# A change to a kernel

A Trainium2 kernel in raw Bass. Each change is traced through the code before it is run; then its result is given, and at the end why.

## The inputs

From the reference program:

~~~python
D_MODEL = 1024
BATCH = 1
SEQ = 1024
DEPTH = 1
DEC_BATCH = 8
DEC_SEQ = 1
PAST_LEN = 8192
PAGE_SIZE = 128
D_MIX = 2 * D_MODEL
D_LRU = D_MIX // 2
D_SSD = D_MIX - D_LRU
LRU_HEADS = 16
LRU_BS = D_LRU // LRU_HEADS
LRU_C = 8.0
SSD_HEAD_DIM = 64
SSD_HEADS = D_SSD // SSD_HEAD_DIM
SSD_GROUPS = 2
SSD_STATE = 128
SSD_CHUNK = 128
D_XBC = D_SSD + 2 * SSD_GROUPS * SSD_STATE
CONV_W = 4
D_FF = 256 * ((8 * D_MODEL // 3 + 255) // 256)
D_IN = 2 * D_LRU + D_SSD + D_XBC + SSD_HEADS
EPS = 1e-6
kernel_name = "hymba_rglru_ssd_macaron_step"
~~~

The reference program's inputs, by name, type and shape:

~~~text
x_prompt: float32 [1, 1024, 1024]
x_sample: float32 [8, 1, 1024]
state_lru_conv: float32 [1, 8, 3, 1024]
state_lru_h: float32 [1, 8, 1024]
state_ssd_conv: float32 [1, 8, 3, 1536]
state_ssd_h: float32 [1, 8, 16, 64, 128]
ffn1_norm: float32 [1, 1024]
ffn1_w_gate: float32 [1, 1024, 2816]
ffn1_w_up: float32 [1, 1024, 2816]
ffn1_w_down: float32 [1, 2816, 1024]
mix_norm: float32 [1, 1024]
w_in: float32 [1, 1024, 4624]
lru_conv_w: float32 [1, 4, 1024]
lru_conv_b: float32 [1, 1024]
lru_gate_a_w: float32 [1, 16, 64, 64]
lru_gate_a_b: float32 [1, 1024]
lru_gate_x_w: float32 [1, 16, 64, 64]
lru_gate_x_b: float32 [1, 1024]
lru_lambda: float32 [1, 1024]
lru_out_norm: float32 [1, 1024]
ssd_conv_w: float32 [1, 4, 1536]
ssd_conv_b: float32 [1, 1536]
ssd_dt_bias: float32 [1, 16]
ssd_a_log: float32 [1, 16]
ssd_d: float32 [1, 16]
ssd_norm: float32 [1, 1024]
w_out: float32 [1, 2048, 1024]
ffn2_norm: float32 [1, 1024]
ffn2_w_gate: float32 [1, 1024, 2816]
ffn2_w_up: float32 [1, 1024, 2816]
ffn2_w_down: float32 [1, 2816, 1024]
final_norm: float32 [1024]
~~~

## The kernel

This version passes the check below. Parts that the changes do not touch are left out, as marked.

~~~python
from contextlib import ExitStack
import concourse.bass as bass
from concourse import mybir
F32 = mybir.dt.float32
F32R = mybir.dt.float32r
ALU = mybir.AluOpType
ACT = mybir.ActivationFunctionType
AX_X = mybir.AxisListType.X
P = 128
PROMPT, DEC = 1024, 8
T = PROMPT + DEC
CHUNKS = 3
CH = T // CHUNKS
DM, DFF = 1024, 2816
KT = DM // P
FT = DFF // P
HEADS, HD, GROUPS, NST = 16, 64, 2, 128
GH = HEADS // GROUPS
QC = 128
NCH = PROMPT // QC
XT = 12
TAPS = 4
HIST = TAPS - 1
# ... lines 24 to 26 left out
LAST = len(FFN_BLOCKS) - 1
WHOLE = 2
BEHIND = 3
HT, QT = T // 2, T // 4
NG = FT - 2
# ... lines 32 to 38 left out
    return 6 * q + ORDER.index(name)
def stage_of(j):
    return (j % 6, j // 6) if j < 8 else (j % 2, 2 + (j - 8) // 2)
V_FFN1, V_MIX, V_FFN2, V_FINAL, V_LRU, V_SSD, V_D = (KT * n for n in range(7))
V_COLS = 7 * KT
PAR_TAP, PAR_BIAS, PAR_GA, PAR_GX, PAR_LAM, PAR_NEG = 0, 4, 5, 6, 7, 8
PARS = 9
CT = XT + KT
TOK = NCH + 1
# ... lines 48 to 54 stand in the diff
    def __init__(self, sem, base):
        self.sem, self.base = sem, base
    def past(self, n):
        return self.sem, self.base + n
class Plan:
    def __init__(self):
        self.units, self.at = {}, {}
        self.taken = [0, 0]
    def unit(self, name, src, nk):
        self.units[name] = (len(self.units), src, nk)
    def take(self, name, s):
        self.at[name] = (s, self.taken[s])
# ... lines 67 to 69 left out
def cut(x):
    return x.rearrange("p (c t) -> p c t", c=CHUNKS)
def halves(x):
    return x.rearrange("p (c t) -> p c t", c=2)
def make_plan(d):
    p = Plan()
    for tag, gate_up, down in (("1", d.gate_up1, d.down1), ("2", d.gate_up2, d.down2)):
# ... lines 77 to 92 left out
        for b, (first, n) in enumerate(FFN_BLOCKS):
            for m in range(KT):
                p.unit(("d" + tag, b, m), down[m, :, first * P:(first + n) * P], n)
    def ffn(tag, s):
        for b, (first, n) in enumerate(FFN_BLOCKS):
            for m in range(WHOLE if tag == "2" and b == LAST else KT):
# ... lines 99 to 134 left out
def build(nc, ins, outs):
# ... lines 136 to 146 left out
    with ExitStack() as ctx:
# ... lines 148 to 157 left out
        def at(name, tile, shape, dt=F32, skip=0):
            return nc.alloc_sbuf_tensor_at(name, [P, *shape], dt, offset=base + tile * TB + 4 * skip)
        rstd = sb("rstd", [P, T])
        vecs, ones, eps = sb("vecs", [P, V_COLS]), sb("ones", [P, P]), sb("eps", [P, 1])
        ident, tri, later = sb("ident", [P, P]), sb("tri", [P, P]), sb("later", [P, P])
# ... lines 163 to 167 left out
        dt_tok, a_tok = sb("dt_tok", [P, TOK, HEADS]), sb("a_tok", [P, TOK, HEADS])
        cdec = sb("cdec", [P, NCH, HEADS])
# ... lines 170 to 172 left out
        turned = sb("turned", [P, TOK])
        small = sb("small", [P, 3, DEC])
        dtw, pick = sb("dtw", [P, KT, 2 * HEADS], F32R), sb("pick", [P, HEADS])
        banks = ctx.enter_context(nc.psum_tensor("banks", [P, 8, 512], F32))
        set0, set1, pair = banks[:, 0:3, :], banks[:, 3:6, :], banks[:, 6:8, :]
        sets = (set0, set1)
        twos = [banks[:, n:n + 2, 0:QT] for n in (0, 2, 4, 6)]
        def whole(name):
            return sets[AT[name][0]][:, 0:CHUNKS, 0:CH]
# ... lines 182 to 184 left out
        def ffn_tiles(f, tag, x, tt, bb, gate, up, raw, op, sums, stage, late):
# ... lines 186 to 207 left out
        f1.tot = at("total1", Y + 15, [T])
        f1.c = [at(f"square1_{n}", Y + k, [T]) for n, k in enumerate((16, 12, 13))]
        m1 = Names()
        m1.tot = at("total_mix", XB + 2, [T])
        m1.c = [at(f"square_mix{n}", XB + k, [T]) for n, k in enumerate((3, 6))]
# ... lines 213 to 220 left out
        dt_rows = at("dt_rows", Y, [TOK * QC])
        soft = [at(f"soft{n}", Y + 4, [TOK * HEADS], skip=160 * n) for n in range(4)]
        bc_rows = at("bc_rows", Y + 5, [4 * P])
        state = [at(f"state{n}", Y + 14 + n, [DEC, P]) for n in range(4)]
        upd = [at(f"state_add{n}", Y + k, [DEC, P]) for n, k in enumerate((11, 7))]
        z_early = [at(f"early_z{n}", Y + 5 - n, [T]) for n in range(EARLY)]
        z_back = [at(f"z_back{n}", XB + 3 - n, [T]) for n in range(EARLY)]
        b_dec = [at(f"b_dec{g}", Y + k, [DEC, P]) for g, k in enumerate((8, 9))]
        c_dec = [at(f"c_dec{g}", Y + k, [DEC, P]) for g, k in enumerate((6, 10))]
        segr = at("seg_terms", Y, [HEADS, QC])
        segr_hi = at("seg_high", Y, [HEADS, QC], F32R)
        segr_lo = [at(f"seg_low{g}", Y + 2 + g, [GH, QC], F32R) for g in range(GROUPS)]
        lmat = [at(f"lmat{g}", Y + 2 + g, [GH, QC]) for g in range(GROUPS)]
        e2 = at("e2", Y + 4, [KT, QC])
# ... lines 235 to 238 left out
        cb = at("cb", Y + 8, [GROUPS, QC], skip=256)
        gates = at("gates", Y + 8, [P], skip=512)
        gates2 = at("gates2", Y + 8, [P], skip=768)
        gate_a, gate_x, decay = (at(n, Y + 9 + k, [T]) for k, n in enumerate(("gate_a", "gate_x", "decay")))
        lraw = gelu = [at("lru_even", Y + 12, [T]), at("lru_odd", Y + 14, [T])]
        lacc = at("lru_conv", Y + 13, [T])
        sq, sqn, tl = (at(n, Y + 15 + k, [T]) for k, n in enumerate(("power", "square", "total_lru")))
        zt, t0, t1 = (at(n, XB + k, [T]) for k, n in enumerate(("silu_z", "total_s0", "total_s1")))
# ... lines 247 to 251 left out
        f2 = Names()
        ffn_tiles(f2, "2", XB + 4, R0, Y, ((XB + 1, XB + 2), (XB + 6, XB + 11)), (XB + 3, Y + 16), (XB + 9, XB + 10), (XB + 4, XB + 5), XB + 7,
                  (Y + 17, XB), [(R0, R0 + 2), (R0 + 4, R0 + 6)])
        f2.tot = at("total3", XB, [T])
        f2.c = f2.u
        n_last = FFN_BLOCKS[LAST][1]
        down_at = [(R0 + 8, R0 + 10), (R0 + 12, R0 + 14)] + [(Y + 4 * k + 2, Y + 4 * k + 3) for k in range(4)]
        dw_hi = {m: at(f"down_hi{m}", a, [n_last * P], F32R) for m, (a, b) in enumerate(down_at, WHOLE)}
        dw_lo = {m: at(f"down_lo{m}", b, [n_last * P], F32R) for m, (a, b) in enumerate(down_at, WHOLE)}
# ... lines 261 to 263 left out
        f2.n_at, f2.n_end = pair, banks[:, 2, :]
        f2.g_at, f2.u_at = (whole_set[:, :, 0:CH] for whole_set in (sets[s], sets[1 - s]))
# ... lines 266 to 272 left out
        NORMS = ("ffn1", "mix", "lru", "ssd0", "ssd1", "ffn2", "final")
        squared, added, summed = ({n: sem(f"{n}_{w}") for n in NORMS} for w in ("squared", "added", "summed"))
# ... lines 275 to 279 left out
        f1.mix_ready, f2.mix_ready = counted("mixes_made", 4)
        f1.mix_hi, f2.mix_hi = counted("mixes_high", 4)
        f1.mix_lo, f2.mix_lo = counted("mixes_split", 4)
        f1.rooted, f2.rooted = counted("root_taken", 3)
        f1.taken, f2.taken = counted("plain_taken", 4)
        f1.t_first, f2.t_first = counted("mix_first", 4)
        f1.sums_ready, f2.sums_ready = counted("weight_sums", NG)
        f1.op_high, f2.op_high = counted("operand_high", 7 * NG)
        f1.op_ready, f2.op_ready = counted("operand_split", 7 * NG)
        f1.done, f2.done = counted("products", 7 * NG)
        f1.copied, f2.copied = counted("parts_copied", NG)
        f1.ev, f2.ev = counted("products_read", 6 * NG)
        f1.scaled, f2.scaled = counted("scaled", NG + 1)
        f1.silu, f2.silu = counted("silu_taken", pairs)
        f1.h_ready, f2.h_ready = counted("hidden_ready", pairs)
        f1.h_stored, f2.h_stored = counted("hidden_stored", 32 * pairs)
        f1.hid_hi, f2.hid_hi = counted("hidden_high", FT)
        f1.hidden, f2.hidden = counted("hidden_split", FT)
        f1.raw_landed, f2.raw_landed = zip(*(counted(f"raw_landed{n}", 16 * (NG // 2 + 1)) for n in range(4)))
        f1.stage_landed, f2.stage_landed = zip(*(counted(f"stage_landed{n}", 16 * (FT - 4) // 2) for n in range(2)))
# ... lines 300 to 311 left out
        gained = sem("final_gain")
        t_hi_done, t_split = sem("ssd_total_high"), sem("ssd_total_split")
        y_done_final, y_stored = sem("y_rows_ready"), sem("y_stored")
        piece_done, piece_read, root_taken = sem("piece_products_done"), sem("piece_read"), sem("piece_root_taken")
# ... lines 316 to 331 left out
        skip_ready = sem("skip_ready")
        gate_small = sem("gate_small")
        gates_landed, gate_products, gate_read = sem("gates_landed"), sem("gate_products"), sem("gate_read")
        decays, power, root_sem, gelu_done, mixed_ready, mixed_stored = (
            sem(n) for n in ("decays_ready", "power_ready", "root_ready", "gelu_ready", "mixed_ready", "mixed_stored"))
        mixed_landed, scanned = sem("mixed_landed"), sem("scanned")
        z_silu, gated, z_landed = (sem(n) for n in ("z_silu", "gated", "z_landed"))
        z_stored = [sem(f"z_stored{n}") for n in range(EARLY)]
        NH, NOPS = FT, 7 * NG
# ... lines 341 to 346 stand in the diff
                if u >= 2:
                    sp.wait_ge(split, u - 1)
                sp.dma_start(w_raw[u % 2][:, 0:nk * P], src).then_inc(landed[u % 2], 16)
            def x_tile(k):
                sp.dma_start(f1.x[:, k, :], d.xt[:, k, :]).then_inc(x_landed[k], 16)
            sp.dma_start(vecs[:], d.vecs).then_inc(vecs_landed, 16)
            first = plan.units["g1", 0][1]
            second = plan.units["u1", 0][1]
            sp.dma_start(w_raw[0][:, 0:SIDE], first[:, 0:SIDE]).then_inc(half_landed[0], 16)
# ... lines 356 to 359 left out
            sp.dma_start(w_raw[0][:, SIDE:], first[:, SIDE:]).then_inc(landed[0], 16)
# ... lines 361 to 382 left out
            def load_hidden(f, j):
                if j >= 6:
                    sp.wait_ge(*f.hidden.past(j - 5 if j < 8 else j - 1))
                n, _ = stage_of(j)
# ... lines 387 to 467 left out
            for q in range(XT):
# ... lines 469 to 471 left out
                if q == 4:
                    sp.wait_ge(x_stored, 16 * KT)
                    sp.wait_ge(summed["mix"], 1)
# ... lines 475 to 508 left out
            sp.wait_ge(state_read, 2 * NCH)
# ... lines 510 to 546 left out
            for c, here in enumerate(PIECES):
                for k in range(0, KT, 2):
                    sp.wait_ge(y_done_final, (c * KT + k) // 2 + 1)
                    sp.dma_start(d.y_out[:, k:k + 2, here], f2.x[:, k:k + 2, here]).then_inc(y_stored, 16)
            sp.wait_ge(y_stored, 16 * CHUNKS * KT // 2)
# ... lines 552 to 555 left out
        def gpsimd(pool):
# ... lines 557 to 562 left out
            def split_unit(name):
                u, _, nk = plan.units[name]
# ... lines 565 to 587 left out
            pool.affine_select(out=later[:], in_=later[:], compare_op=ALU.is_gt, fill=0.0, base=0,
                               pattern=[[-1, QC]], channel_multiplier=1).then_inc(consts, 1)
# ... lines 590 to 594 left out
            def ffn(f, skip=0):
# ... lines 596 to 602 left out
                for b, (first, n) in enumerate(FFN_BLOCKS):
                    for m in range(WHOLE if tag == "2" and b == LAST else KT):
                        if b == 0 and m < 2:
                            last = 2 * (m + 1) + 1
                            pool.wait_ge(*f.done.past(max(o for o in range(NOPS) if o % RING in (last - 1, last)) + 1))
                        split_unit(("d" + tag, b, m))
            def split_resident(m):
                u, _, nk = plan.units["d2", LAST, m]
                n = nk * P
                pool.wait_ge(used, U(("d2", 0 if m < WHOLE + 2 else 1, KT - 1)) + 1)
# ... lines 613 to 618 left out
            def first_seg_terms():
                pool.wait_ge(dt_ready, 1)
                pool.tensor_tensor(segr[:], tri[:].unsqueeze(1).broadcast_to([P, HEADS, QC]),
                                   a_tok[:, 0, :].unsqueeze(2).broadcast_to([P, HEADS, QC]), ALU.mult).then_inc(segr_ready, 1)
            for q in range(XT):
                split_unit(("xbc", q))
                if q == 1:
                    pool.memset(dt_rows[:, T:TOK * QC], 0.0).then_inc(cleared, 1)
# ... lines 627 to 631 left out
            def total(name, k, tot):
# ... lines 633 to 635 left out
                pool.tensor_tensor(tot[:], tot[:], sqn[:], ALU.add).then_inc(added[name], 1)
            for c in range(NCH):
# ... lines 638 to 645 left out
                if c < NCH - 1:
                    for g in range(GROUPS):
                        mine = a_lo[:, c + 1, g * GH:(g + 1) * GH].bitcast(F32)
                        pool.tensor_tensor(segr_lo[g][:], tri[:].unsqueeze(1).broadcast_to([P, GH, QC]),
                                           mine.unsqueeze(2).broadcast_to([P, GH, QC]), ALU.mult).then_inc(segr_low, 1)
# ... lines 651 to 669 left out
        def source(f, q, name):
            first, second = f.raw[2 * q % 4], f.raw[2 * q % 4 + 1]
# ... lines 672 to 675 left out
        def tensor(pe):
# ... lines 677 to 688 left out
            def products(name, hi, lo, hooks=None, ready=None, base=0):
                u, _, nk = plan.units[name]
# ... lines 691 to 699 left out
            def sums(name, tot, adds):
# ... lines 701 to 704 left out
                end.then_inc(summed[name], 1)
            def sums_ssd(g):
# ... lines 707 to 712 left out
                end.then_inc(summed[f"ssd{g}"], 1)
# ... lines 714 to 728 left out
            def norm_sum(f, name, adds):
                pe.wait_ge(*f.taken.past(3))
                pe.wait_ge(added[name], adds)
                for c in range(TOK):
                    rows = QC if c < NCH else DEC
                    end = pe.matmul(f.n_at[0:rows, 0, c * HEADS:(c + 1) * HEADS], f.tot[:, c * QC:c * QC + rows],
                                    ones[:, 0:HEADS], start=True, stop=True)
                end.then_inc(summed[name], 1)
            def norm_spread(f, name):
                pe.wait_ge(*f.rooted.past(2))
                for c in range(TOK):
                    rows = QC if c < NCH else DEC
# ... lines 741 to 744 left out
                end.then_inc(summed[name], 1)
# ... lines 746 to 784 left out
            def ffn(f):
                for q in range(NG):
                    group(f, q)
                for b, (first, n) in enumerate(FFN_BLOCKS):
                    for m in range(WHOLE if f.tag == "2" and b == LAST else KT):
                        if b == 0 and m == 0:
                            pe.wait_ge(*f.ev.past(read_number(NG - 1, "p3")))
                        products(("d" + f.tag, b, m), f.hh[first:first + n], f.hl[first:first + n],
                                 ready=f.hidden.sem if m == 0 else None, base=f.hidden.base + first)
# ... lines 794 to 840 left out
            def dt_unit():
                out = bank_set("dt")
                pe.wait_ge(dtw_split, 1)
                for turn in range(2):
                    for c in range(CHUNKS):
                        for g in range(4):
                            k, rows = 4 * turn + g, slice(g * 2 * HEADS, (g + 1) * 2 * HEADS)
# ... lines 848 to 858 left out
            def dt_widen():
                pe.wait_ge(dt_ready, 1)
                for h in range(HEADS):
                    for n, row in enumerate((dt_tok, a_tok)):
                        to = h // 2 * 2 + n
                        pe.matmul(pair[h % 2 * HD:(h % 2 + 1) * HD, 1, to * DEC:(to + 1) * DEC],
                                  row[0:DEC, NCH, h:h + 1].broadcast_to([DEC, HD]),
                                  ident[0:DEC, 0:DEC], start=True, stop=True)
                pe.matmul(pair[:, 1, 256:256 + P], ones[:], a_tok[:, 0:NCH, :].rearrange("p c h -> p (c h)"),
                          start=True, stop=True).then_inc(dt_wide, 1)
            def bc_turn():
                pe.wait_ge(dt_abs, 1)
                pe.wait_ge(xbc_ready, 4)
                for m in range(4):
                    end = pe.transpose(pair[0:DEC, 0, m * P:(m + 1) * P], xbc[:, m, PROMPT:T], ident[:])
                end.then_inc(bc_turned, 1)
            for q in range(XT):
                hooks = {0: {6: lambda: sums("mix", m1.tot, KT - 1)}, 3: {3: dt_turn}, 4: {6: bc_turn}, 5: {5: dt_widen}}.get(q)
# ... lines 877 to 882 left out
            def slot(c):
                here = slice(c * QC, (c + 1) * QC)
                def turn():
# ... lines 886 to 890 left out
                    for t in range(KT):
                        end = pe.transpose(set1[:, t // 4, t % 4 * P:(t % 4 + 1) * P], xbc[:, 4 + t, here], ident[:])
                    end.then_inc(x_turned, 1)
                    for g in range(GROUPS):
                        pe.transpose(set1[:, 2, g * P:(g + 1) * P], xbc[:, g, here], ident[:])
                    for g in range(GROUPS):
                        end = pe.matmul(set1[:, 2, (2 + g) * P:(3 + g) * P], xbc[:, g, here], xbc[:, 2 + g, here],
                                        start=True, stop=True)
                    end.then_inc(b_turned, 1)
                def seg(g):
# ... lines 901 to 908 left out
                    for n in range(2):
                        to, h = (set1 if g else pair)[:, n, :], g * GH + 4 * n
# ... lines 911 to 914 left out
                        for low, part in enumerate((segr_hi[:, h:h + 4, :], segr_lo[g][:, 4 * n:4 * n + 4, :])):
                            end = pe.matmul(to, later_r[:], part.rearrange("p h t -> p (h t)"),
                                            start=(low == 0), stop=(low == 1))
                    end.then_inc(seg_done, 1)
                def widen():
                    pe.wait_ge(lmat_exp, 2 * c + 1)
                    for h in range(HEADS):
                        t = h // 2
                        end = pe.matmul(pair[h % 2 * HD:(h % 2 + 1) * HD, t // 4, t % 4 * QC:(t % 4 + 1) * QC],
                                        a_tok[:, c, h:h + 1].broadcast_to([P, HD]), tri[:], start=True, stop=True)
                    end.then_inc(e2_done, 1)
                def outputs(g):
                    diag, off = (pair[:, 0, :], pair[:, 1, :]) if g else (set1[:, 2, :], set1[:, 0, :])
# ... lines 928 to 938 left out
                    for h in range(GH):
                        pe.matmul(diag[h % 2 * HD:(h % 2 + 1) * HD, h // 2 * QC:(h // 2 + 1) * QC],
                                  xdt[:, g * GH + h, :], lmat[g][:, h, :], start=True, stop=True)
                    for t in range(GH // 2 if c else 0):
                        pe.matmul(off[:, t * QC:(t + 1) * QC],
                                  ht[:, g * GH + 2 * t:g * GH + 2 * t + 2, :].rearrange("p h c -> p (h c)"),
                                  xbc[:, 2 + g, here], start=True, stop=True)
                    pe.matmul(carry, btok[:, g, :], xdd[g][:].rearrange("p h c -> p (h c)"),
                              start=True, stop=True).then_inc(y_products, 1)
                def gate():
# ... lines 949 to 953 left out
                    h0, h1 = slice(0, HD), slice(HD, P)
                    pe.matmul(set1[:, 2, 0:DEC], w[h0, :], lacc[h0, PROMPT:T], start=True, stop=True).then_inc(gate_small, 1)
                    for k in range(2):
                        tokens = slice(k * 512, (k + 1) * 512)
                        pe.matmul(pair[:, k, :], w[h1, :], lacc[h1, tokens], start=True, stop=True)
# ... lines 959 to 969 left out
            for c in range(NCH):
                slot(c)
            for t in range(EARLY, KT):
                if t == EARLY + 1:
                    pe.wait_ge(gate_read, 2 * NCH)
                hooks = {4: lambda: sums("lru", tl, KT - 1)} if t == 4 else None
# ... lines 976 to 986 left out
                        end = nine(out, u, 4 * g + k, tiles_of(s_hi), tiles_of(s_lo), 4 * g + k, k == 0, k == 3)
                    end.then_inc(half_done if g == 0 else used, 1)
            s = AT["os", KT - 1, 0][0]
            pe.wait_ge(set_free[s], plan.before_ffn2[s])
            plain(f2, ("g2", 0), f2.g_at, ready=x3_split)
            pe.wait_ge(set_free[1 - s], plan.before_ffn2[1 - s])
            plain(f2, ("u2", 0), f2.u_at)
            second_plain(f2)
# ... lines 995 to 1008 stand in the diff
                        pe.wait_ge(split, U(("d2", LAST, m)) + 1)
                        if m in (WHOLE, 5):
                            n = AT["d2", LAST, WHOLE - 1][0] ^ (m < 5)
                            pe.wait_ge(set_free[n], plan.taken[n])
                    else:
                        pe.wait_ge(piece_read, (c - 1) * (KT - WHOLE) + m - WHOLE + 1)
                    for k in range(n_last):
                        for n, (w, x) in enumerate(((dw_hi, f2.hh), (dw_hi, f2.hl), (dw_lo, f2.hh))):
                            end = pe.matmul(piece_bank(m, here), w[m][:, k * P:(k + 1) * P], x[FFN_BLOCKS[LAST][0] + k][:, here],
                                            start=(k == 0 and n == 0), stop=(k == n_last - 1 and n == 2))
# ... lines 1019 to 1025 stand in the diff
                    act.wait_ge(added[name], k - 2)
                act.activation(f.c[k % 2][:] if k else f.tot[:], src, ACT.Square).then_inc(squared[name], 1)
            def freed(name):
                s, n = AT[name]
                act.wait_ge(set_free[s], n + 1)
            def root(name, to, scale):
                s, n = AT["sum", name]
                act.wait_ge(summed[name], 1)
                act.activation(cut(to[:]), whole(("sum", name)), ACT.Sqrt, bias=eps[:, 0:1], scale=scale).then_inc(set_free[s], 1)
# ... lines 1035 to 1038 left out
            def first_operand(f, k, gain):
                scale = vecs[:, gain + k:gain + k + 1]
                return act.activation(f.bh[k][:], f.x[:, k, :].rearrange("p (a t) -> p a t", a=2), ACT.Copy, scale=scale)
            def mix_first(f, k, gain):
                act.activation(f.tf[k][:, 2, :], f.x[:, k, HT:T], ACT.Copy,
                               scale=vecs[:, gain + k:gain + k + 1]).then_inc(f.t_first.sem, 1)
# ... lines 1045 to 1050 left out
            def norm_root(f, name):
                act.wait_ge(summed[name], 1)
                sums = f.n_at[:, 0, 0:TOK * HEADS].rearrange("p (c h) -> p c h", h=HEADS)
                act.activation(turned[:, 0:NCH], sums[:, 0:NCH, 0], ACT.Sqrt, bias=eps[:, 0:1], scale=1.0 / DM)
                act.activation(turned[0:DEC, NCH:TOK], sums[0:DEC, NCH:TOK, 0], ACT.Sqrt, bias=eps[0:DEC, 0:1],
                               scale=1.0 / DM).then_inc(f.rooted.sem, 1)
            def norm_spread(f, name):
                act.wait_ge(summed[name], 2)
                act.activation(halves(rstd[:, 0:PROMPT]), f.n_at, ACT.Copy)
                act.activation(rstd[:, PROMPT:T], f.n_end[:, 0:DEC], ACT.Copy).then_inc(f.rooted.sem, 1)
# ... lines 1061 to 1088 left out
            def first_silu(f):
                act.wait_ge(*f.scaled.past(1))
                for tile in f.g[0]:
                    last = act.activation(tile[:], tile[:], ACT.Silu)
                last.then_inc(f.silu.sem, 1)
            def halved(x):
                return x.rearrange("p (c t) -> p c t", c=2)
            def part(f, q):
# ... lines 1097 to 1116 left out
            def group(f, q, extra=None):
                part(f, q)
# ... lines 1119 to 1141 left out
            def first_weights(s, landing, part):
                act.wait_ge(landing, 16)
                act.activation(w_hi[s][:, part], w_raw[s][:, part], ACT.Copy).then_inc(first_high_parts, 1)
            def first_square(k):
                if k >= 4:
                    act.wait_ge(added["ffn1"], k - 3)
                act.activation(f1.c[k % 3][:] if k else f1.tot[:], f1.x[:, SQUARES[k], :], ACT.Square).then_inc(squared["ffn1"], 1)
            first_weights(0, half_landed[0], slice(0, SIDE))
            first_high(0)
            first_weights(1, half_landed[1], slice(0, SIDE))
            for k in range(1, 3):
                first_high(k)
            first_weights(0, landed[0], slice(SIDE, KT * P))
            first_high(3)
            first_weights(1, landed[1], slice(SIDE, KT * P))
# ... lines 1157 to 1182 left out
            def prepare():
# ... lines 1184 to 1186 left out
                act.activation(lam[:, 1, :], lam[:, 1, :], ACT.Exp, scale=-1.0).then_inc(lam_exp, 1)
            groups_and_down(f1, {1: prepare})
            for m in range(KT):
                freed(("d1", LAST, m))
                act.activation(u_hi[:, m, :], f1.x[:, m, :], ACT.Copy, scale=vecs[:, V_MIX + m:V_MIX + m + 1]).then_inc(u_hi_done, 1)
                square("mix", m, f1.x[:, m, :], m1)
            root("mix", rstd, 1.0 / DM)
            def first_tap(q, raw, acc):
                act.activation(acc[:], raw[:], ACT.Identity,
                               scale=pars[:, q, HIST:HIST + 1], bias=pars[:, q, PAR_BIAS:PAR_BIAS + 1]).then_inc(tap0, 1)
                act.activation(tail[:, q, :], raw[:, PROMPT - HIST:T], ACT.Copy).then_inc(tails, 1)
            def dec_copies():
# ... lines 1199 to 1202 left out
                act.activation(cdec[:], pair[:, 1, 256:256 + P].rearrange("p (c h) -> p c h", c=NCH), ACT.Exp).then_inc(dec_ready, 1)
            def bc_copy():
                act.wait_ge(bc_turned, 1)
                act.activation(bc_rows[0:DEC, :], pair[0:DEC, 0, :], ACT.Copy).then_inc(bc_copied, 1)
            def decode_terms(t):
# ... lines 1208 to 1218 left out
                for b in range(DEC):
                    last = act.activation(upd[t % 2][:, b, :], b_dec[g][:, b, :], ACT.Copy, scale=dve_small[:, b:b + 1])
                last.then_inc(dec_terms, 1)
            for q in range(XT):
# ... lines 1223 to 1228 left out
                if q == 3:
                    act.wait_ge(dt_abs, 1)
                    act.activation(soft[0][:], soft[0][:], ACT.Exp, scale=-1.0).then_inc(dt_exp, 1)
# ... lines 1232 to 1238 left out
            def lru_gates(t):
# ... lines 1240 to 1249 left out
                for to, rows, at_rows, cols, bias in ((gate_a, h0, h0, 0, PAR_GA), (gate_x, h0, h1, 0, PAR_GX),
                                                      (gate_a, h1, h1, DEC, PAR_GA), (gate_x, h1, h0, DEC, PAR_GX)):
                    last = sigmoid(to[rows, PROMPT:T], set1[at_rows, 2, cols:cols + DEC], at_rows, bias)
                last.then_inc(gate_read, 1)
                for to, at_rows, bias in ((gate_a, h1, PAR_GA), (gate_x, h0, PAR_GX)):
                    last = sigmoid(halves(to[h1, 0:PROMPT]), pair[at_rows, 0:2, :], at_rows, bias)
                last.then_inc(gate_read, 1)
# ... lines 1257 to 1267 left out
            def lru_root(t):
                act.wait_ge(power, t + 1)
                act.activation(sq[:], sq[:], ACT.Sqrt).then_inc(root_sem, 1)
# ... lines 1271 to 1273 left out
            def seg_terms(c):
                act.wait_ge(seg_done, 2 * c)
                act.wait_ge(a_split, 1)
                for h in range(HEADS):
                    last = act.activation(segr_hi[:, h, :], tri[:], ACT.Copy, scale=a_hi[:, c, h:h + 1].bitcast(F32))
                last.then_inc(segr_ready, 1)
# ... lines 1280 to 1289 left out
            for c in range(NCH):
# ... lines 1291 to 1302 left out
                for g in range(GROUPS):
                    act.wait_ge(seg_done, 2 * c + g + 1)
                    act.activation(lmat[g][:].rearrange("p (a h) t -> p a (h t)", a=2), (set1 if g else pair)[:, 0:2, :],
# ... lines 1306 to 1314 left out
                if c:
# ... lines 1316 to 1319 left out
                    act.activation(e2[:].rearrange("p (a t) i -> p a (t i)", a=2), pair[:], ACT.Exp).then_inc(e2_exp, 1)
                    lru_gelu(c - 1)
                if c < NCH - 1:
# ... lines 1323 to 1327 left out
            lru_gates(NCH - 1)
            lru_square(NCH - 2)
            lru_decays(NCH - 1)
            lru_root(NCH - 1)
            lru_gelu(NCH - 1)
# ... lines 1333 to 1345 left out
            def lru_high(k):
                act.wait_ge(mixed_landed, 16 * KT)
                act.wait_ge(outputs_stored, 32)
                act.activation(l_hi[:, k, :], l_f32[:, k, :], ACT.Copy, scale=vecs[:, V_LRU + k:V_LRU + k + 1]).then_inc(l_hi_done, 1)
            for t in range(EARLY, KT):
                if t == 4:
                    root("lru", tl, 1.0 / DM)
# ... lines 1353 to 1359 left out
            for k in range(KT):
                if k >= 6:
                    z_square(k)
                act.activation(s_hi[:, k, :], xbc[:, 4 + k, :], ACT.Copy, scale=vecs[:, V_SSD + k:V_SSD + k + 1]).then_inc(s_hi_done, 1)
            for g, t in enumerate((t0, t1)):
                act.wait_ge(added[f"ssd{g}"], 3)
                act.activation(t_hi[:], t[:], ACT.Copy).then_inc(t_hi_done, 1)
                root(f"ssd{g}", t, 2.0 / DM)
# ... lines 1368 to 1381 left out
            def piece_square(c, m):
                here = PIECES[c]
                if m < WHOLE:
                    if c == 0:
                        freed(("d2", LAST, m))
                else:
                    act.wait_ge(piece_read, c * (KT - WHOLE) + m - WHOLE + 1)
                if m >= 3:
                    act.wait_ge(added["final"], (KT - 1) * c + m - 2)
                elif c and m:
                    act.wait_ge(added["final"], (KT - 1) * c)
                to = f2.c[m % 2] if m else f2.tot
                act.activation(to[:, here], f2.x[:, m, here], ACT.Square).then_inc(squared["final"], 1)
# ... lines 1395 to 1409 stand in the diff
                dve.wait_ge(squared[name], k + 1)
                if k:
                    dve.drain()
                    dve.tensor_tensor(f.tot[:], f.tot[:], f.c[k % 2][:], ALU.add).then_inc(added[name], 1)
            def reciprocal(name, to):
                s, n = AT["sum", name]
                dve.wait_ge(set_free[s], n + 1)
                dve.reciprocal(to[:], to[:])
                dve.drain()
# ... lines 1419 to 1426 left out
            def norm_turned(f):
                dve.wait_ge(*f.rooted.past(1))
                dve.reciprocal(turned[:, 0:NCH], turned[:, 0:NCH])
                dve.reciprocal(turned[0:DEC, NCH:TOK], turned[0:DEC, NCH:TOK]).then_inc(f.rooted.sem, 1)
# ... lines 1431 to 1454 left out
            def weight_sums(f, q):
                first, second = f.raw[2 * q % 4], f.raw[2 * q % 4 + 1]
                a11, a12, a21, a22 = first[:, 0:512], first[:, 512:1024], second[:, 0:512], second[:, 512:1024]
# ... lines 1458 to 1468 left out
            def scale(tile):
                return dve.tensor_tensor(tile[:], tile[:], rstd[:], ALU.mult)
            def product(f, i, n):
# ... lines 1472 to 1474 left out
                last = dve.tensor_tensor(f.u[n][:], f.g[i % 2][n][:], f.u[n][:], ALU.mult)
                if n:
                    last.then_inc(f.h_ready.sem, 1)
            def corners(f, q, between):
                last = q == NG - 1
                dst = f.u if q % 2 else f.g[(q // 2 + 1) % 2]
                c11, c12, c21 = dst[0][:, 0:HT], dst[0][:, HT:T], dst[1][:, 0:HT]
                c22, part = dst[1][:, HT:T], f.p[:]
# ... lines 1483 to 1495 left out
                join("p2", part, c11)
                join("p6", part, c21)
                join("p5", c21, part)
                join("p7", part, c22, (c21, c21))
                join("p3", part, c12)
                dve.drain()
                if not last:
                    dve.tensor_tensor(dst[0][:], dst[0][:], rstd[:], ALU.mult)
                return lambda: join("p4", c21, c21)
            def last_corner(f, q, finish):
                dst = f.u if q % 2 else f.g[(q // 2 + 1) % 2]
                finish()
                if q == NG - 1:
                    for j in range(5, 8):
                        hidden_low(f, j)
                    scale(dst[0])
                dve.drain()
                scale(dst[1]).then_inc(f.scaled.sem, 1)
            def hidden_low(f, j):
                n, _ = stage_of(j)
                dve.wait_ge(*f.hid_hi.past(j + 1))
                dve.tensor_tensor(f.hl[j][:], f.stage[n][:], f.hh[j][:].bitcast(F32), ALU.subtract).then_inc(f.hidden.sem, 1)
            def groups(f, extra):
                def opening():
                    dve.wait_ge(*f.taken.past(4))
                    norm_ready(f)
                    scale(f.g[0][0])
                first = {"p2": opening, "p6": lambda: scale(f.g[0][1]).then_inc(f.scaled.sem, 1),
                         "p5": lambda: (scale(f.u[0]), scale(f.u[1])), "p7": lambda: product(f, 0, 0),
                         "p3": lambda: (product(f, 0, 1), weight_sums(f, 1))}
                lows = {name: lambda j=j: hidden_low(f, j) for j, name in enumerate(("p2", "p6", "p5", "p7", "p3"))}
# ... lines 1527 to 1531 left out
                for q in range(NG):
# ... lines 1533 to 1536 left out
                    elif q == 0:
                        between = first
# ... lines 1539 to 1597 left out
            def prepare_steps():
# ... lines 1599 to 1605 left out
                for g in (2, 3):
                    dve.drain()
                    last = dve.tensor_tensor(pick[:], pick[:], ident[:, g * 2 * HEADS:(2 * g + 1) * HEADS], ALU.add)
                last.then_inc(dtw_split, 1)
# ... lines 1610 to 1623 left out
            for k in range(1, KT):
                dve.wait_ge(squared["ffn1"], k + 1)
                dve.drain()
                dve.tensor_tensor(f1.tot[:], f1.tot[:], f1.c[k % 3][:], ALU.add).then_inc(added["ffn1"], 1)
# ... lines 1628 to 1681 left out
            def dt_finish():
# ... lines 1683 to 1689 left out
                parts = [s[:] for s in soft[0:3]]
# ... lines 1691 to 1699 left out
                dve.tensor_tensor(a_lo, a_tok[:, 0:NCH, :], a_hi.bitcast(F32), ALU.subtract).then_inc(a_split, 1)
            def chunk_input(c):
# ... lines 1702 to 1705 left out
                dve.tensor_tensor(xdt[:], set1[:, 0:2, :].rearrange("p b (h c) -> p (b h) c", c=HD),
                                  dt_tok[:, c, :].unsqueeze(2).broadcast_to([P, HEADS, HD]), ALU.mult).then_inc(xdt_ready, 1)
# ... lines 1708 to 1733 left out
            def skip_and_state(c, g):
                here = slice(c * QC, (c + 1) * QC)
                rows = slice(4 * g, 4 * g + 4)
# ... lines 1737 to 1748 left out
                part = e2[:, rows, :]
                dve.tensor_tensor(part, part, off.rearrange("p (t i) -> p t i", t=4), ALU.mult).then_inc(off_read, 1)
# ... lines 1751 to 1758 left out
                dve.tensor_tensor(y, y, part, ALU.add).then_inc(y_done, 1)
# ... lines 1760 to 1791 left out
            for c in range(NCH):
# ... lines 1793 to 1798 left out
                dve.tensor_tensor(cb[:], set1[:, 2, 2 * P:4 * P].rearrange("p (g i) -> p g i", g=2),
                                  tri[:].unsqueeze(1).broadcast_to([P, GROUPS, QC]), ALU.mult)
# ... lines 1801 to 1811 left out
                scaled(("lx", c), lraw[c % 2][:], rstd)
# ... lines 1813 to 1824 left out
                scaled(("ly", c), gelu[c % 2][:], rstd)
# ... lines 1826 to 1831 left out
            lru_input(NCH - 1)
            lru_power(NCH - 1)
            dve.drain()
            scaled(("z", EARLY), zt[:], rstd)
            lru_scan_input(NCH - 1)
            lru_scan(NCH - 1)
            lru_mix(NCH - 1)
            def z_gate(t):
                dve.drain()
                if t > EARLY:
                    scaled(("z", t), zt[:], rstd)
# ... lines 1843 to 1847 left out
            for t in range(EARLY, KT):
# ... lines 1849 to 1851 left out
                if t == 5:
                    reciprocal("lru", tl)
                    dve.wait_ge(seg_done, 2 * NCH)
                    dve.tensor_copy(later_r[:], ones[:])
# ... lines 1856 to 1858 left out
            for m in range(KT):
                dve.drain()
                scaled(("ol", m), rstd[:], tl)
# ... lines 1862 to 1869 left out
                dve.tensor_tensor(f2.x[:, m, :], f2.x[:, m, :], rstd[:], ALU.add)
                if m == 4:
                    reciprocal("ssd0", t0)
                if m == 6:
                    reciprocal("ssd1", t1)
            for m in range(KT):
                for g, (r, done) in enumerate(((t0, half_done), (t1, used))):
# ... lines 1877 to 1879 left out
                    dve.tensor_tensor(cut(rstd[:]), sets[s][:, 0:CHUNKS, 0:CH], cut(r[:]), ALU.mult).then_inc(set_free[s], 1)
                    dve.drain()
                    last = dve.tensor_tensor(f2.x[:, m, :], f2.x[:, m, :], rstd[:], ALU.add)
                last.then_inc(x3_wide, 1)
# ... lines 1884 to 1893 left out
            def piece_residual(c, m):
                here = PIECES[c]
                if m >= WHOLE:
                    n = c * (KT - WHOLE) + m - WHOLE
                    dve.wait_ge(piece_done, n + 1)
                    tile = f2.x[:, m, here]
                    dve.scalar_tensor_tensor(tile, piece_bank(m, here), 0.5, tile, ALU.mult, ALU.add).then_inc(piece_read, 1)
            def piece_add(c, m):
                here = PIECES[c]
                dve.wait_ge(squared["final"], c * KT + m + 1)
                if m:
                    dve.drain()
                    dve.tensor_tensor(f2.tot[:, here], f2.tot[:, here], f2.c[m % 2][:, here],
# ... lines 1907 to 1927 stand in the diff
            block.sync(sync)
            block.gpsimd(gpsimd)
            block.scalar(scalar)
            block.tensor(tensor)
            block.vector(vector)
def kernel(x_prompt, x_sample, state_lru_conv, state_lru_h, state_ssd_conv, state_ssd_h,
           ffn1_norm, ffn1_w_gate, ffn1_w_up, ffn1_w_down, mix_norm, w_in,
           lru_conv_w, lru_conv_b, lru_gate_a_w, lru_gate_a_b, lru_gate_x_w, lru_gate_x_b,
           lru_lambda, lru_out_norm, ssd_conv_w, ssd_conv_b, ssd_dt_bias, ssd_a_log, ssd_d,
# ... lines 1937 to 1951 left out
    def gate_up(gate, up):
        return np.stack([tiles(gate), tiles(up)], 1).reshape(2 * FT, P, DM)
# ... lines 1954 to 1971 left out
    d_rows = np.broadcast_to(np.asarray(ssd_d)[0][:, None], (HEADS, HD)).reshape(DM)
# ... lines 1973 to 1975 left out
    ins = {
# ... lines 1977 to 1984 left out
        "heads": np.broadcast_to(np.stack([np.asarray(ssd_dt_bias)[0], np.asarray(ssd_a_log)[0]]), (P, 2, HEADS)),
# ... lines 1986 to 1992 left out
    outs = {"y": [P, KT, T], "tail": [P, CT, HIST + DEC], "kept": [P, CT, (HIST - 1) * DEC],
            "lru_h": [P, KT, 1 + DEC],
            "prompt_state": [P, DM], "state_out": [KT, P, DEC, NST]}
# ... lines 1996 to 2002 left out
    def rows(v):
        v = np.moveaxis(np.moveaxis(v, 0, -1), 0, -2)
        return v.reshape(v.shape[:-2] + (-1,))
    y = rows(y)
# ... lines 2007 to 2010 left out
    def conv_states(tail, kept):
        prompt = rows(tail[:, :, 0:HIST])
        kept = rows(kept).swapaxes(0, 1)
        return prompt[None, None], np.concatenate([kept, rows(tail[:, :, HIST:])[:, None]], 1)[None]
    p_lru_conv, s_lru_conv = conv_states(lru_tail, lru_kept)
    p_ssd_conv, s_ssd_conv = conv_states(ssd_tail, ssd_kept)
    h_rows = rows(lru_h)
# ... lines 2018 to 2023 left out
~~~

## The check

Each version is built for the chip and then run in the instruction-level simulator with its race detector on. The run must end, and the outputs must be finite and agree with the reference within bounds. A version can fail by a data race, a semaphore race, a deadlock, NaN or inf, wrong values, a read of memory that it has not written, or a refusal by the build. The simulator fills memory that was never written with NaN and refuses most reads of bytes that still belong to an earlier tile. The race detector takes semaphore waits and drains, with what follows from them, as order. Queue order serves between TensorE's matmuls and transposes, except in the row-tile case below; on another engine it does not order a compute instruction's write after an earlier compute instruction's read, whatever the distance. It also counts as data races, when nothing orders them, two engines on one PSUM bank and 32-partition quadrant, reads included; two matmuls from different row tiles of one tiling mode into one bank and quadrant; and two Pool instructions in which different Q7 cores both read or both write the same 16 partitions, the cores being counted from each operand's start partition. A wait on an engine's compute instruction covers its earlier compute instructions. Most reads of SBUF or PSUM bytes last written under another tensor's name are refused, padding included.

## Change 1, to the kernel above

~~~diff
--- before.py
+++ after.py
@@ -48,7 +48,7 @@
 EARLY = 2
 HIGHS = {2: (), 3: (), 4: (), 5: (0, 1, 2), 6: (3, 4, 5, 6, 7), 7: ()}
 SIDE = 512
-PIECES = [slice(0, 376), slice(376, 752), slice(752, T)]
+PIECES = [slice(0, 512), slice(512, 896), slice(896, T)]
 class Names:
     pass
 class Count:
@@ -341,6 +341,13 @@
         def piece_bank(m, here):
             s = AT["d2", LAST, WHOLE - 1][0] ^ (m < 5)
             return sets[s][:, (m - WHOLE) % 3, 0:here.stop - here.start]
+        def piece_chunks(c):
+            return [(t // QC, t, min(QC, T - t)) for t in range(PIECES[c].start, PIECES[c].stop, QC)]
+        def piece_sums(c):
+            first, full = PIECES[c].start // QC, PIECES[c].stop // QC
+            return first, full, pair[:, c % 2, 0:8 * (full - first)].rearrange("p (j n) -> p j n", n=8)[:, :, 0]
+        rest = 8 * (NCH - PIECES[CHUNKS - 1].start // QC)
+        last_rows = pair[0:DEC, (CHUNKS - 1) % 2, rest:rest + 1]
         def sync(sp):
             def load(name):
                 u, src, nk = plan.units[name]
@@ -995,14 +1002,24 @@
             ffn(f2)
             def last_sum(c):
                 here, end = PIECES[c], c == CHUNKS - 1
-                out = pair[:, c % 2, 0:here.stop - here.start]
                 pe.wait_ge(added["final"], (KT - 1) * (c + 1) - end)
                 if end:
-                    pe.wait_ge(root_taken, 1)
-                    pe.matmul(out, ones[:], f2.tot[:, here], start=True, stop=False)
                     pe.wait_ge(squared["final"], CHUNKS * KT)
-                pe.matmul(out, ones[:], (f2.c[(KT - 1) % 2] if end else f2.tot)[:, here], start=not end,
-                          stop=True).then_inc(summed["final"], 1)
+                parts = (f2.tot, f2.c[(KT - 1) % 2]) if end else (f2.tot,)
+                if c >= 2:
+                    pe.wait_ge(y_done_final, KT // 2 * (c - 1))
+                for j, (_, t, rows) in enumerate(piece_chunks(c)):
+                    for n, part in enumerate(parts):
+                        last = pe.matmul(pair[0:rows, c % 2, 8 * j:8 * j + 8], part[:, t:t + rows], ones[:, 0:8],
+                                         start=(n == 0), stop=(n == len(parts) - 1))
+                last.then_inc(summed["final"], 1)
+            def last_spread(c):
+                pe.wait_ge(root_taken, 2 * (c + 1))
+                for j, t, rows in piece_chunks(c):
+                    at = t - PIECES[c].start
+                    last = pe.matmul(pair[:, c % 2, at:at + rows], turned[0:rows, j:j + 1].broadcast_to([rows, P]),
+                                     ident[0:rows, 0:rows], start=True, stop=True)
+                last.then_inc(summed["final"], 1)
             for c, here in enumerate(PIECES):
                 for m in range(WHOLE, KT):
                     if c == 0:
@@ -1019,7 +1036,10 @@
                     end.then_inc(piece_done, 1)
                     if c and m == WHOLE:
                         last_sum(c - 1)
+                    if c and m == WHOLE + 1:
+                        last_spread(c - 1)
             last_sum(CHUNKS - 1)
+            last_spread(CHUNKS - 1)
         def scalar(act):
             def square(name, k, src, f):
                 if k >= 3:
@@ -1395,15 +1415,17 @@
                 act.activation(f2.x[:, m, here], f2.x[:, m, here], ACT.Copy,
                                scale=vecs[:, V_FINAL + m:V_FINAL + m + 1]).then_inc(gained, 1)
             def piece_root(c):
-                act.wait_ge(summed["final"], c + 1)
-                here = PIECES[c]
-                act.activation(rstd[:, here], pair[:, c % 2, 0:here.stop - here.start], ACT.Sqrt, bias=eps[:, 0:1],
-                               scale=1.0 / DM).then_inc(root_taken, 1)
+                act.wait_ge(summed["final"], 2 * c + 1)
+                first, full, sums = piece_sums(c)
+                end = act.activation(turned[:, first:full], sums, ACT.Sqrt, bias=eps[:, 0:1], scale=1.0 / DM)
+                if c == CHUNKS - 1:
+                    end = act.activation(turned[0:DEC, NCH:TOK], last_rows, ACT.Sqrt, bias=eps[0:DEC, 0:1], scale=1.0 / DM)
+                end.then_inc(root_taken, 1)
             for c in range(CHUNKS):
                 for m in range(KT):
-                    piece_square(c, m)
                     if c and m == WHOLE:
                         piece_root(c - 1)
+                    piece_square(c, m)
             piece_root(CHUNKS - 1)
         def vector(dve):
             def add(name, k, f):
@@ -1907,21 +1929,30 @@
                                       ALU.add).then_inc(added["final"], 1)
             def piece_scale(c, k):
                 here = PIECES[c]
+                n = here.stop - here.start
                 if k == 0:
-                    dve.wait_ge(root_taken, c + 1)
-                    dve.reciprocal(rstd[:, here], rstd[:, here])
-                    dve.drain()
+                    dve.wait_ge(summed["final"], 2 * c + 2)
                 dve.wait_ge(gained, c * KT + k + 2)
                 two = f2.x[:, k:k + 2, here]
-                dve.tensor_tensor(two, two, rstd[:, here].unsqueeze(1).broadcast_to([P, 2, here.stop - here.start]),
+                dve.tensor_tensor(two, two, pair[:, c % 2, 0:n].unsqueeze(1).broadcast_to([P, 2, n]),
                                   ALU.mult).then_inc(y_done_final, 1)
+            def piece_root(c):
+                first, full, _ = piece_sums(c)
+                dve.wait_ge(root_taken, 2 * c + 1)
+                end = dve.reciprocal(turned[:, first:full], turned[:, first:full])
+                if c == CHUNKS - 1:
+                    end = dve.reciprocal(turned[0:DEC, NCH:TOK], turned[0:DEC, NCH:TOK])
+                end.then_inc(root_taken, 1)
             for c in range(CHUNKS):
                 for m in range(KT):
                     piece_residual(c, m)
-                    if c and 3 <= m < 7:
-                        piece_scale(c - 1, 2 * (m - 3))
+                    if c and m == WHOLE:
+                        piece_root(c - 1)
+                    if c and m >= 4:
+                        piece_scale(c - 1, 2 * (m - 4))
                     if (c, m) != (CHUNKS - 1, KT - 1):
                         piece_add(c, m)
+            piece_root(CHUNKS - 1)
             for k in range(0, KT, 2):
                 piece_scale(CHUNKS - 1, k)
         with nc.Block() as block:
~~~

### Trace

1. Hunks in order.
 - `PIECES` becomes 0:512, 512:896, 896:1032, that is widths 512, 384, 136.
 - New helpers are `piece_chunks`, `piece_sums`, `rest` and `last_rows`, over `pair` (banks 6 and 7).
 - On TensorE, `last_sum` writes token-major sums to `pair[0:rows, c % 2, 8j:8j+8]`. `last_spread` is new, and each of the two increments `summed["final"]`.
 - In the PE loop `last_spread(c - 1)` comes after m = 3, and again at the end.
 - ScalarE `piece_root` writes `turned` rather than `rstd`, and is issued before `piece_square(c, 2)`.
 - VectorE gets a `piece_root` (reciprocal on `turned`, a second `root_taken` increment). `piece_scale` reads `pair`, and moves to m = 4..7.

2. Shapes. `piece_chunks(0)` gives (0,0,128), (1,128,128), (2,256,128), (3,384,128); chunk 1 gives j = 4, 5, 6; chunk 2 gives (7,896,128), (8,1024,8). `piece_sums` gives first/full of 0/4, 4/7, 7/8, reading 32, 24 and 8 columns with stride 8. `rest` = 8*(8-7) = 8, so `last_rows` is `pair[0:8, 0, 8:9]`. In `last_sum`, `enumerate` restarts j at 0, so the 8-row chunk lands in columns 8:16 of bank 6. These agree. `turned` is `[P, TOK]`, TOK = 9, and index 8 fits.

3. Does the wider piece still fit the products? `piece_bank` is `sets[s][:, (m - WHOLE) % 3, 0:512]`: 512 fp32 is exactly one 2 KiB bank, the limit the Trainium skill's PSUM page states for one matmul. m = 2..4 take three banks of one set and m = 5..7 three of the other, all outside `pair`. The pieces are contiguous and cover 1032, so no token is missed.

4. `last_sum` operands: stationary `part[:, t:t + rows]` is [128, rows], moving `ones[:, 0:8]`, output [rows, 8]. For c = 2 two parts accumulate: j = 0 n = 0 starts, n = 1 adds, then j = 1 n = 0 starts again in the same bank, clearing bits on quadrant 0. Does that destroy the first sum? The j = 0 group has finished, and `first_mm` clears bits, not data. The sum stays.

5. `last_spread`: stationary `turned[0:rows, j:j+1]` broadcast to [rows, 128], moving `ident[0:rows, 0:rows]`, so output column n holds token n's value on all 128 partitions. `at` = t minus the piece start: 0, 128, 256, 384 for c = 0; 0, 128, 256 for c = 1; 0, 128 for c = 2 (the last of 8 columns). Every column that `piece_scale` reads, 0:512, 0:384, 0:136, is written. The K = 8 matmul and the K = 128 one in bank 6 both start at row 0 and are of different tile sizes, so they are not two row tiles of one mode; each starts its own group, in disjoint columns.

6. `summed["final"]` values. PE order is sum0 = 1, spread0 = 2, sum1 = 3, spread1 = 4, sum2 = 5, spread2 = 6. ScalarE waits `2 * c + 1` = 1, 3, 5 and VectorE waits `2 * c + 2` = 2, 4, 6. They match.

7. `root_taken` has two incrementers. ScalarE brings 2c+1; VectorE waits 2c+1 and brings 2c+2; PE waits 2(c+1). Could ScalarE's next increment come before VectorE's and meet the wait wrongly? ScalarE `piece_root(c + 1)` waits `summed` at 2c+3, that is `last_sum(c + 1)`, which PE issues after `last_spread(c)`, itself behind `root_taken` at 2(c+1). Strictly alternating; no ambiguity.

8. Deadlock, c = 1. ScalarE: square(1,0), square(1,1) (needs `added` 7, all of piece 0), then `piece_root(0)` waiting for `summed` 1. PE: products (1,2) need `piece_read` 1, then `last_sum(0)` needs `added` 7. Neither needs square(1,2). VectorE: add(1,0), add(1,1), residual(1,2) on `piece_done` 7, then `piece_root(0)`. Then square(1,2) needs `piece_read` 7, given by residual(1,2), ahead of VectorE's root wait. PE (1,3) needs `piece_read` 2, then spread0 needs `root_taken` 2. VectorE at m = 3 needs `piece_done` 8, issued before the spread. At m = 4, `piece_done` 9 is behind the spread, whose reciprocal is already issued at m = 2. No cycle.

9. c = 2 repeats with bank 7 and the `summed` and `root_taken` counts +2: `piece_scale(1, 0..6)` at m = 4..7. At the end: `last_sum(2)` needs `added` 20 (three sevens less the omitted add), `squared` 24, `y_done_final` 4. Scales of piece 0 finished in c = 1. ScalarE root 2, VectorE root 2 and spread 2 follow, then the four last scales. `gained` waits are 8c + k + 2; the increment's loop function has its head in left-out lines, but the printed indices use m and `here`, the call list holds only `piece_square` and `piece_root`, and neither count nor position there depends on the new order except for the root's move, checked in step 8.

10. Bank 6 conflicts. Sum0 is written, ScalarE reads it, spread0 overwrites it after `root_taken` 2, which VectorE raises only after waiting on ScalarE's read. VectorE then reads the spread behind `summed` 2. The next writer is `last_sum(2)`, behind `pe.wait_ge(y_done_final, KT // 2 * (c - 1))` = 4, all four reads of piece 0. Bank 7: sum1, root, spread1, scales of piece 1; no later writer. While VectorE reads bank 6 for piece 0, PE writes sums only to bank 7. Before sum0, group products also used banks 6 and 7 through `twos`; `added` at 7 stands behind VectorE's earlier reads, and ScalarE's reads of the second FFN's groups come before the squares those adds wait for. Ordered.

11. `turned` hazards. Earlier readers are PE's spread for `f2`, before sum0 on PE; ScalarE waits on sum0, which covers it. The earlier VectorE reciprocal is behind `f.rooted.past(2)` on the PE. Within the tail, pieces use columns 0:4, 4:7, 7:8 and 8:9 (rows 0:8), so a later root does not touch columns a spread reads. The two reciprocals write disjoint cells, so no drain is needed between them. ScalarE's increment on its second activation covers the first.

12. SBUF sums. PE reads `f2.tot[:, 0:512]` while VectorE adds in 512 and up: disjoint. For c = 2 PE reads `f2.c[1][:, 896:1032]`, written by square(2,7), behind `squared` 24.

13. VectorE legality: `two` is SBUF [P, 2, n], the other input PSUM broadcast over 2; the skill's PSUM page allows one PSUM tensor input. The removed drain served reciprocal to multiply on `rstd`; that path now passes through PE and `summed`. The reciprocal in `turned` is not read by VectorE again. `rstd` has no reader left in the tail.

14. Values: sum over 128 partitions of the squares, scale 1/DM, eps, root, reciprocal, spread by fp32 identity, the same form as `norm_root` and `norm_spread` use. `ident` and `ones` have allocations of their own, and no printed line here overwrites them.

15. Weighing: no fault was met. The riskiest new access is sum 2 rewriting bank 6 while piece 0's scales read it; the `y_done_final` wait closes it. The alternating `root_taken` closes by the PE chain. The forecast is a pass, with a small remainder for left-out lines.

Verdict before the run: it passes the check (chance of passing: 88 in 100).

### Result

The version passed the check. It also gave the right result on a Trainium2 chip.

## Why change 1 passed

A near version failed with a data race:

~~~text
PsumBankConflict: PSUM bank conflict (core 0): PE WRITE(banks) and the earlier DVE READ(banks) both use PSUM bank 7, partitions 0-31, and nothing orders them: the earlier instruction is DVE instruction #1263 and engine PE is only synchronized with DVE instructions through #1262.
Prior Instruction I-23406 : DVE TensorTensor wait:S[final_gain]>=16 out=[dt.float32@x2_215_set+6704:[[8256, 128], [1032, 2], [1, 384]]] in=[dt.float32@x2_215_set+6704:[[8256, 128], [1032, 2], [1, 384]], dt.float32@banks_set+3584:[[4096, 128], [0, 2], [1, 384]]] op=AluOpType.mult  update:S[y_rows_ready]++1
[cut]
~~~

From that version to this one:

~~~diff
--- before.py
+++ after.py
@@ -346,6 +346,7 @@
         def piece_sums(c):
             first, full = PIECES[c].start // QC, PIECES[c].stop // QC
-            return first, full, pair[:, 1, 384 + 8 * first:384 + 8 * full].rearrange("p (j n) -> p j n", n=8)[:, :, 0]
-        last_rows = pair[0:DEC, 1, 384 + 8 * NCH:384 + 8 * NCH + 1]
+            return first, full, pair[:, c % 2, 0:8 * (full - first)].rearrange("p (j n) -> p j n", n=8)[:, :, 0]
+        rest = 8 * (NCH - PIECES[CHUNKS - 1].start // QC)
+        last_rows = pair[0:DEC, (CHUNKS - 1) % 2, rest:rest + 1]
         def sync(sp):
             def load(name):
@@ -1006,13 +1007,13 @@
                     pe.wait_ge(squared["final"], CHUNKS * KT)
                 parts = (f2.tot, f2.c[(KT - 1) % 2]) if end else (f2.tot,)
-                for j, t, rows in piece_chunks(c):
+                if c >= 2:
+                    pe.wait_ge(y_done_final, KT // 2 * (c - 1))
+                for j, (_, t, rows) in enumerate(piece_chunks(c)):
                     for n, part in enumerate(parts):
-                        last = pe.matmul(pair[0:rows, 1, 384 + 8 * j:392 + 8 * j], part[:, t:t + rows], ones[:, 0:8],
+                        last = pe.matmul(pair[0:rows, c % 2, 8 * j:8 * j + 8], part[:, t:t + rows], ones[:, 0:8],
                                          start=(n == 0), stop=(n == len(parts) - 1))
                 last.then_inc(summed["final"], 1)
             def last_spread(c):
                 pe.wait_ge(root_taken, 2 * (c + 1))
-                if c >= 2:
-                    pe.wait_ge(y_done_final, KT // 2 * (c - 1))
                 for j, t, rows in piece_chunks(c):
                     at = t - PIECES[c].start
~~~

The tightest place is `last_sum(2)`, which PE issues while VectorE may still be multiplying piece 1 out of bank 7. What keeps it right is `pair[0:rows, c % 2, 8 * j:8 * j + 8]`: the sums go to bank 6, whose last readers are piece 0's four scales. `pe.wait_ge(y_done_final, KT // 2 * (c - 1))` waits for 4, those scales; the `added["final"]` wait of 20 already implies them, so the bank choice carries the weight.

The near version put every sum in `pair[..., 1, ...]`, bank 7, columns 384 and up. Its message shows the read at `banks_set+3584`, which is 7 * 512, with 384 columns and `final_gain` 16 = 8 + 6 + 2: the scale of piece 1 with k = 6. In VectorE's order it comes right after `piece_residual(2, 7)`. PE reaches that residual through `squared["final"]` 24, since `piece_square(2, 7)` waits for `piece_read` 18. Hence likely order through #1262 but not #1263.

Disjoint columns do not help: the PSUM page of the Trainium skill and the message both go by bank and 32-partition quadrant, and the skill page gives such a collision as a hardware error.

The trace in hindsight. The forecast was right. Step 10 decided it: sum 2 goes to bank 6, piece 0's scales are finished, and bank 7 has no later writer after spread 1.

Step 9 is false where it says that the `gained` function "has its head in left-out lines". The diff's line 1395 follows directly on the `squared["final"]` activation, so the increment is the end of `piece_square`: 8 per piece, which fits `c * KT + k + 2`.

Step 15 names the `y_done_final` wait as what closes the risk. It does hold, but `added` 20 already covers piece 0's scales. Step 5's remark on tile sizes was a judgement, and the race detector's pass agrees with it.

To carry over. When small PSUM results move into a bank that another engine still reads, follow the last read of the whole bank and quadrant, not of the columns, and check which wait of the writer reaches that very instruction.
